# A change to a kernel

A Trainium2 kernel in raw Bass for eight cores. Each change is traced through the code before it is run; then its result is given, and at the end why.

## The inputs

From the reference program:

~~~python
D_MODEL = 1024
BATCH = 8
SEQ = 2048
DEPTH = 4
DEC_BATCH = 128
DEC_SEQ = 4
PAST_LEN = 16384
D_MIX = D_MODEL
D_POOL = D_MIX // 4
POOL_WINDOWS = (2, 4, 8, 16)
POOL_GROUPS = len(POOL_WINDOWS)
POOL_GC = D_POOL // POOL_GROUPS
POOL_PAST = max(POOL_WINDOWS) - 1
D_SCONV = (D_MIX - D_POOL) // 2
D_CCONV = D_MIX - D_POOL - D_SCONV
SCONV_K = 3
CCONV_K = 31
FFN_K = 3
D_FF = ((8 * D_MODEL // 3 + 127) // 128) * 128
D_IN = D_POOL + 3 * D_SCONV + 2 * D_CCONV
EPS = 1e-6
def setup_inputs(seed: int = 0) -> dict:
    key = jax.random.key(seed)
    ks = iter(jax.random.split(key, 32))
    def nrm(shape, s):
        return jax.random.normal(next(ks), shape, jnp.float32) * s
    return {
        "x_prompt": nrm((BATCH, SEQ, D_MODEL), 1.0),
        "x_sample": nrm((DEC_BATCH, DEC_SEQ, D_MODEL), 1.0),
        "c_prompt": nrm((BATCH, D_MODEL), 1.0),
        "c_sample": nrm((DEC_BATCH, D_MODEL), 1.0),
        "state_pool": nrm((DEPTH, DEC_BATCH, POOL_PAST, D_POOL), 1.0),
        "state_sconv": nrm((DEPTH, DEC_BATCH, SCONV_K - 1, D_SCONV), 1.0),
        "state_cconv": nrm((DEPTH, DEC_BATCH, CCONV_K - 1, D_CCONV), 0.5),
        "state_ffn": nrm((DEPTH, DEC_BATCH, FFN_K - 1, 2 * D_FF), 1.0),
        "w_ada": nrm((DEPTH, D_MODEL, 6 * D_MODEL), 0.5 * D_MODEL ** -0.5),
        "b_ada": nrm((DEPTH, 6 * D_MODEL), 0.01),
        "g_mix_pre": 1.0 + nrm((DEPTH, D_MODEL), 0.05),
        "g_mix_post": 1.0 + nrm((DEPTH, D_MODEL), 0.05),
        "g_ffn_pre": 1.0 + nrm((DEPTH, D_MODEL), 0.05),
        "g_ffn_post": 1.0 + nrm((DEPTH, D_MODEL), 0.05),
        "w_in": nrm((DEPTH, D_MODEL, D_IN), D_MODEL ** -0.5),
        "pool_w": nrm((DEPTH, POOL_GROUPS, POOL_GC, POOL_GC), POOL_GC ** -0.5),
        "pool_scale": 1.0 + nrm((DEPTH, D_POOL), 0.1),
        "sconv_w": nrm((DEPTH, SCONV_K, D_SCONV), SCONV_K ** -0.5),
        "cconv_w": nrm((DEPTH, CCONV_K, D_CCONV), CCONV_K ** -0.5),
        "cconv_b": nrm((DEPTH, D_CCONV), 0.01),
        "cln_g": 1.0 + nrm((DEPTH, D_CCONV), 0.05),
        "cln_b": nrm((DEPTH, D_CCONV), 0.01),
        "w_out": nrm((DEPTH, D_MIX, D_MODEL), D_MIX ** -0.5),
        "w_up": nrm((DEPTH, D_MODEL, 2 * D_FF), D_MODEL ** -0.5),
        "ffn_conv_w": nrm((DEPTH, FFN_K, 2 * D_FF), FFN_K ** -0.5),
        "w_down": nrm((DEPTH, D_FF, D_MODEL), D_FF ** -0.5),
    }
~~~

## The kernel

This version passes the check below. Parts that the changes do not touch are left out, as marked.

~~~python
import itertools
import numpy as np
import concourse.bass as bass
import concourse.mybir as mybir
from concourse.bass_utils import run_bass_kernel_spmd
F32 = mybir.dt.float32
BF16 = mybir.dt.bfloat16
AF = mybir.ActivationFunctionType
ALU = mybir.AluOpType
NCORES = 8
D = 1024
KC = 8
DEPTH = 4
SEQ = 2048
NS = 64
DP, DS, DC, DFF = 256, 384, 384, 2816
DIN = 2176
NFC = 44
NPAIR = 22
EPS = 1e-6
NPC = 512
NPIECE = SEQ // NPC
NCOL = NPC + NS
HP, HS, HC, HF = 15, 2, 30, 2
RPW = NPC + 28
OT_P, OT_S = 0, 2 * (HP + NS)
OT_C = OT_S + 3 * (HS + 32)
OT_F = OT_C + 3 * (HC + NS)
NOT = OT_F + NFC * (HF + 32)
PO = {}
_o = 0
for _n, _r in (("b_ada", 48), ("g_mix_pre", 8), ("g_mix_post", 8), ("g_ffn_pre", 8), ("g_ffn_post", 8),
               ("pool_scale", 2), ("sconv_w", 9), ("cconv_b", 3), ("cln_g", 3),
               ("cln_b", 3), ("ffn_conv_w", 132)):
    PO[_n] = _o
    _o += _r
# ... lines 37 to 43 stand in the diff
    return ("p", "s") if q == NPIECE - 1 else ("p",)
def ncols(seg):
    return NPC if seg == "p" else NS
class Done:
    def __init__(self, nc, name, known, step=1):
        self.sem, self.name, self.step, self.known = nc.alloc_semaphore(name), name, step, known
        self.value, self.made = 0, {}
    def inc(self, key):
        self.value += self.step
        self.made[key] = self.value
        return self.sem
    def at(self, key):
        if self.known is None:
            return self.made.get(key, self.step)
        return self.known[self.name][key]
class Queue:
    def __init__(self, engine):
        self.engine, self.past = engine, {}
    def wait_ge(self, done, key):
        v = done.at(key)
        if self.past.get(done.name, 0) < v:
            self.engine.wait_ge(done.sem, v)
            self.past[done.name] = v
class Banks:
    def __init__(self, banks):
        self.banks, self.last, self.of = list(banks), {}, {}
    def take(self, g):
        i = self.banks.pop(0)
        self.banks.append(i)
        before = self.last.get(i)
        self.last[i] = g
        return i, before
    def leave(self, i):
        self.banks.remove(i)
        return self.last[i]
def program(nc, known):
    def din(name, shape):
        return nc.dram_tensor(name, list(shape), F32, kind="ExternalInput").ap()
    def dout(name, shape):
        return nc.dram_tensor(name, list(shape), F32, kind="ExternalOutput").ap()
    xp_d = din("xp", [NPIECE, 128, KC * NPC])
    xs_d = din("xs", [128, KC * NS])
    cc_d = din("cc", [128, KC * 17])
    stp_d = din("st_pool", [DEPTH, 128, 2 * 16 * HP])
    sts_d = din("st_sconv", [DEPTH, 128, 3 * 16 * HS])
    stc_d = din("st_cconv", [DEPTH, 128, 3 * 16 * (HC + 4)])
    stf_d = din("st_ffn", [DEPTH, 128, NFC * 16 * HF])
    wada_d = din("w_ada", [DEPTH, 16, 128, KC * 384])
    pt_d = din("ptab", [128, DEPTH * NPT])
    cw_d = din("cconv_cw", [DEPTH, 128, 96 * 32])
    win_d = {name: din(f"w_in_{name}", [DEPTH, 128, KC * n]) for name, c0, n in WIN_PARTS}
    pw_d = din("pool_w", [2, 64, DEPTH * 2 * 64])
    wout_d = din("w_out", [DEPTH, KC, 128, KC * 128])
    wup_d = din("w_up", [DEPTH, NPAIR, 2, 128, KC * 128])
    wdn_d = din("w_down", [DEPTH, KC, 128, NPAIR * 128])
    gl_d = nc.dram_tensor("gated_rows", [3, 128, HC + NPC], BF16).ap()
    gls_d = nc.dram_tensor("gated_rows_s", [3, 128, 16 * (HC + 4)], BF16).ap()
    yp_d = dout("yp", [NPIECE, 128, KC * NPC])
    ys_d = dout("ys", [128, KC * NS])
# ... lines 103 to 109 stand in the diff
    def alloc(words):
        lo = top[0]
        top[0] += words
        assert top[0] <= nwords, top[0]
        return lo
    def at(lo, words, dt=F32):
        ap = arena[:, lo:lo + words]
        return ap if dt == F32 else ap.bitcast(dt)
    def new(words, dt=F32):
        return at(alloc(words), words, dt)
    def chunks(lo, n, dt):
        full = at(lo, n * (NCOL if dt == F32 else NCOL // 2), dt).rearrange("p (c n) -> p c n", c=n)
        return {"full": full, "p": [full[:, c, 0:NPC] for c in range(n)], "s": [full[:, c, NPC:NCOL] for c in range(n)],
                "sall": full[:, :, NPC:NCOL]}
    def prompt_chunks(n):
        full = new(n * NPC).rearrange("p (c n) -> p c n", c=n)
        return {"full": full, "p": [full[:, c, :] for c in range(n)]}
    X = [prompt_chunks(KC), chunks(alloc(KC * NCOL), KC, F32)]
    hm_lo = alloc(KC * NCOL // 2)
    hf_lo = alloc(KC * NCOL // 2)
    H = [chunks(hm_lo, KC, BF16), chunks(hf_lo, KC, BF16)]
    CAT = chunks(hf_lo, KC, BF16)
    AA = chunks(alloc(NPAIR * NCOL // 2), NPAIR, BF16)
    WR_lo = [alloc(WSLOT) for _ in range(NWS)]
    PT = new(DEPTH * NPT).rearrange("p (l n) -> p l n", l=DEPTH)
    DVA = [new(6 * KC * 17).rearrange("p (w c s) -> p w c s", w=6, c=KC) for _ in range(DEPTH)]
    ones_b = new(64, BF16)
    ones_f = new(128)
    invcnt = new(30).rearrange("p (c t) -> p c t", c=2)
    PW = new(DEPTH * 2 * 64, BF16).rearrange("p (l c n) -> p l c n", l=DEPTH, c=2)
    RS = [{"p": new(NPC)} for _ in range(2)]
    RS[1]["s"] = new(NS)
    SQ = new(NSQ * NPC // 2, BF16).rearrange("p (c n) -> p c n", c=NSQ)
    tn_lo = alloc(4 * NPC)
    TN = [at(tn_lo + i * NPC, NPC) for i in range(4)]
    TN2 = [at(tn_lo + i * 2 * NPC, 2 * NPC).rearrange("p (c n) -> p c n", c=2) for i in range(2)]
    HOT = new(16)
    HALO_P = [new(2 * HP).rearrange("p (c n) -> p c n", c=2) for _ in range(DEPTH)]
    HALO_S = [new(3 * HS).rearrange("p (c n) -> p c n", c=3) for _ in range(DEPTH)]
    HALO_C = [new(3 * HC // 2, BF16).rearrange("p (c n) -> p c n", c=3) for _ in range(DEPTH)]
# ... lines 150 to 192 left out
    for i in range(NACC):
        if i == 2:
            for _ in range(NUPB):
# ... lines 196 to 205 left out
    FF = chunks(ff_lo, KC, F32)
# ... lines 207 to 235 left out
    wh_in = [[Done(nc, f"wh_in{i}_{g}", known, 16) for g in range(2)] for i in range(NWS)]
    dones = [*gl_out, *gls_out, *rp_in, *rps_in, pe_done, act_done, dve_done, pt_in, cc_in, xs_in, *x_in[0], *x_in[1], *y_out, ys_out, stp_in, sts_in, stc_in, stf_in,
             *ot_out.values(), copied, pw_in, cw_in, *w_in,
             *[h for s in wh_in for h in s]]
    pe, act, dve, pool, sp = Queue(nc.tensor), Queue(nc.scalar), Queue(nc.vector), Queue(nc.gpsimd), Queue(nc.sync)
    wplan = []
    def plan_mod(l, blk):
        wplan.append((("ada", l, blk), wada_d[l, blk], KC, 384, ("mod", l, blk)))
    ada_at = {}
    def place(l, *places):
        for b, at_ in enumerate(places):
            ada_at.setdefault(at_, []).append((l, b))
    place(0, *[("start",)] * 6, *[("mix", -1)] * 2, *[("turn", -1)] * 6, ("up", 0, 0), ("up", 0, 1))
    place(1, *[("up", 0, j) for j in (3, 7, 11, 15, 19)], *[("mix", 0)] * 3, ("down", 0, 0), ("down", 0, 1),
          *[("up", 1, j) for j in (0, 2, 4, 6, 8, 10)])
    for l in (2, 3):
        t0 = 2 * l - 3
        place(l, ("up", t0, 14), ("up", t0, 18), *[("mix", t0)] * 2, ("down", t0, 0), ("down", t0, 1),
              *[("up", t0 + 1, j) for j in (3, 8, 13, 18)], ("mix", t0 + 1), ("down", t0 + 1, 0),
              *[("up", t0 + 2, j) for j in (0, 3, 6, 9)])
    def ada(*at_):
        return ada_at.get(at_, [])
    def unit(t):
        return UNITS[t] if 0 <= t < len(UNITS) else None
    def plan_down(u, mos):
        for mo in mos:
            wplan.append((("wd", *u, mo), wdn_d[u[0], mo], NPAIR, 128, ("o1", *u, mo, segs_of(u[1])[-1])))
    for b in ada("start"):
        plan_mod(*b)
    for t in range(-1, len(UNITS)):
        F, M = unit(t), unit(t + 1)
        if F:
            for j in range(NPAIR):
                wplan.append((("wu", *F, j), wup_d[F[0], j], KC, 256, ("u", *F, j, 1, segs_of(F[1])[-1])))
                for b in ada("up", t, j):
                    plan_mod(*b)
        if M:
            seg = segs_of(M[1])[-1]
            for name, c0, n in WIN_PARTS:
                wplan.append(((name, *M), win_d[name][M[0]], KC, n, (name, *M, n // 128 - 1, seg)))
# ... lines 276 to 282 stand in the diff
            for mo in range(KC):
                wplan.append((("wo", *M, mo), wout_d[M[0], mo], KC, 128, ("o0", *M, mo, seg)))
# ... lines 285 to 291 stand in the diff
    windex = {e[0]: i for i, e in enumerate(wplan)}
    def wview(key):
        i = windex[key]
        nk, n = wplan[i][2], wplan[i][3]
        return at(WR_lo[i % NWS], nk * n // 2, BF16).rearrange("p (k c) -> p k c", k=nk)
    def whalf(key, g):
        return at(WR_lo[windex[key] % NWS] + g * 512, 512, BF16).rearrange("p (k c) -> p k c", k=KC)
    norm_before = {}
    for stream in range(2):
        order = [(*u, which) for u in UNITS if u[1] % 2 == stream for which in ("pre0", "post0", "pre1", "post1")]
        norm_before.update(zip(order[1:], order))
    sq_order = []
    def squares_of(n, ks):
        if n:
            sq_order.extend((n, "p", k) for k in ks)
            if ks[-1] == KC - 1 and "s" in segs_of(n[1]):
                sq_order.extend([(n, "s", 0), None])
    for t in range(-1, len(UNITS)):
# ... lines 310 to 321 stand in the diff
            return SQ[:, sq_index[(n, seg, k)] % NSQ, :]
        return SQ[:, sq_index[(n, seg, 0)] % NSQ, k * NS:(k + 1) * NS]
    FREED_BY = {"mod": dve_done, "hb": act_done, "cg": dve_done, "bg": dve_done, "gb": act_done, "ga": dve_done, "up": act_done,
                "cv": act_done, "pm": act_done,  "ln1": dve_done, "ln2": dve_done, "o0": act_done, "o1": act_done, "u": act_done}
    def pe_program():
        def take(g):
            i, before = ring.take(g)
            ring.of[g] = bank[i]
            if before is not None:
                pe.wait_ge(FREED_BY[before[0]], ("free", before))
            return ring.of[g]
        def wait_weights(key):
            pe.wait_ge(w_in[windex[key] % NWS], key)
        def group(g, seg, nk, lhs, rhs, before=None):
            out = take(g)
            for k in range(nk):
                if before:
                    before(k)
                ins = nc.tensor.matmul(out[:, 0:ncols(seg)], lhsT=lhs(k), rhs=rhs(k), start=(k == 0), stop=(k == nk - 1))
            ins.then_inc(pe_done.inc(g), 1)
        def stat(n, k):
            pe.wait_ge(act_done, ("sq", n, "p", k))
            if k == 0 and n in norm_before:
                pe.wait_ge(act_done, ("ln", norm_before[n], "p"))
            nc.tensor.matmul(STAT[n[1] % 2]["p"], lhsT=ones_b, rhs=sq_buf(n, "p", k), start=(k == 0), stop=(k == KC - 1)
                             ).then_inc(pe_done.inc(("st", n, "p", k)), 1)
        def stat_s(n):
            if "s" not in segs_of(n[1]):
                return
            pe.wait_ge(act_done, ("sq", n, "s", 0))
            if "s" in segs_of(norm_before[n][1]):
                pe.wait_ge(act_done, ("ln", norm_before[n], "s"))
            else:
                before = ring.leave(6)
                pe.wait_ge(FREED_BY[before[0]], ("free", before))
            for k in range(KC):
                ins = nc.tensor.matmul(STAT[1]["s"], lhsT=ones_b, rhs=sq_buf(n, "s", k), start=(k == 0), stop=(k == KC - 1))
            ins.then_inc(pe_done.inc(("st", n, "s", 0)), 1)
        def mod_block(l, blk):
            wait_weights(("ada", l, blk))
# ... lines 362 to 368 left out
        def row(wname, sub, u, mo, nk, src, inside=None):
            wait_weights((wname, *u, mo))
            wv = wview((wname, *u, mo))
            for seg in segs_of(u[1]):
                group((f"o{sub}", *u, mo, seg), seg, nk, lambda k: wv[:, k, :], lambda k: src[seg][k], inside if seg == "p" else None)
# ... lines 374 to 379 left out
            return before
        def up_proj(t, F, M, P):
            l, q = F
            for j in range(NPAIR):
                for gv in range(2):
                    pe.wait_ge(wh_in[windex[("wu", l, q, j)] % NWS][gv], ("wu", l, q, j))
                    wv = whalf(("wu", l, q, j), gv)
                    for seg in segs_of(q):
                        before = h_ready(F, 1, seg) if j == 0 and gv == 0 else None
                        if P and seg == "p" and j == 0 and gv == 1:
                            before = lambda k: stat((*P, "post1"), 6) if k == 4 else None
                        if P and seg == "p" and j == 1 and gv == 0:
                            before = lambda k: stat((*P, "post1"), 7) if k == 0 else None
                        group(("u", l, q, j, gv, seg), seg, KC, lambda k: wv[:, k, :], lambda k: H[1][seg][k], before)
                if P and j == 1:
                    stat_s((*P, "post1"))
                if M and 7 <= j < 11:
                    stat((*M, "pre0"), 2 * (j - 7))
                    stat((*M, "pre0"), 2 * (j - 7) + 1)
                if M and j == 11:
                    stat_s((*M, "pre0"))
                for b in ada("up", t, j):
                    mod_block(*b)
        def mix_in(t, M):
            l, q = M
            segs = segs_of(q)
            def project(name, c, first=False):
                wait_weights((name, l, q))
                wv = wview((name, l, q))
                for seg in segs:
                    group((name, l, q, c, seg), seg, KC, lambda k: wv[:, k, c * 128:(c + 1) * 128], lambda k: H[0][seg][k],
                          h_ready(M, 0, seg) if first else None)
            for c in range(3):
                project("gb", c, first=(c == 0))
                project("ga", c)
            for ch in range(2):
                project("up", ch)
            for c in range(3):
                project("hb", c)
                project("cg", c)
# ... lines 420 to 425 stand in the diff
                    if seg == "p":
                        pe.wait_ge(rp_in[c], ("rp", l, q, c))
                    else:
                        pe.wait_ge(rps_in[c % 2], ("rps", l, c))
                    out = take(("cv", l, q, c, seg))
                    for i in range(8):
                        for g in range(4):
                            if seg == "p":
                                rhs = RP[c][:, g, 4 * i:4 * i + NPC]
                            else:
                                rhs = RPS[c % 2][:, g].rearrange("p (b j) -> p b j", j=HC + 4)[:, :, 4 * i:4 * i + 4]
                            ins = nc.tensor.matmul(out[32 * g:32 * g + 32, 0:ncols(seg)], lhsT=CW[:, (c * 4 + g) * 8 + i, :], rhs=rhs,
                                                   start=(i == 0), stop=(i == 7))
                    ins.then_inc(pe_done.inc(("cv", l, q, c, seg)), 1)
            for ch in range(2):
                pe.wait_ge(pw_in, ("pw", 1))
                for seg in segs:
                    pe.wait_ge(dve_done, ("pls", l, q, ch, seg))
                    group(("pm", l, q, ch, seg), seg, 1, lambda k: PW[:, l, ch, :],
                          lambda k: PLS[ch][:, 0:NPC] if seg == "p" else PLS[ch][:, NPC:NCOL])
        def layer_sums(M):
            l, q = M
            for seg in segs_of(q):
                o, n = (0, NPC) if seg == "p" else (NPC, NS)
                pe.wait_ge(dve_done, ("vs", l, q, 2, seg))
                group(("ln1", l, q, seg), seg, 1, lambda k: ones_f, lambda k: VS[:, o:o + n])
                pe.wait_ge(dve_done, ("vqs", l, q, 2, seg))
                group(("ln2", l, q, seg), seg, 1, lambda k: ones_f, lambda k: VQS[:, o:o + n])
        def mix_out(M, F):
            n = (*M, "post0")
            for seg in segs_of(M[1]):
                for c in range(2):
                    pe.wait_ge(act_done, ("cat", *M, c, seg))
                for c in range(2, 5):
                    pe.wait_ge(dve_done, ("cat", *M, c, seg))
                for c in range(5, 8):
                    pe.wait_ge(act_done, ("cat", *M, c, seg))
# ... lines 463 to 469 stand in the diff
            post1 = (*F, "post1") if F else None
            post0, pre1 = [(*M, which) if M else None for which in ("post0", "pre1")]
            if F:
# ... lines 473 to 518 stand in the diff
                stat_s(post1)
            elif M:
                stat(post0, KC - 1)
                stat_s(post0)
                for c in range(KC):
                    stat(pre1, c)
                stat_s(pre1)
                for b in ada("turn", t):
                    mod_block(*b)
        pe.wait_ge(dve_done, ("ones",))
        for b in ada("start"):
            mod_block(*b)
        for c in range(KC):
            stat((*UNITS[0], "pre0"), c)
        for t in range(-1, len(UNITS)):
            beside(t, unit(t), unit(t + 1), unit(t - 1))
    def act_program():
        def run(out, in_, func, **kw):
            return nc.scalar.activation(out=out, in_=in_, func=func, **kw)
        warmed = itertools.count()
        def warm(func):
            i = next(warmed) % 16
            run(HOT[:, i:i + 1], ones_f[:, 0:1], func)
        def square_free(n, seg, k):
            i = sq_index[(n, seg, k)]
            for key in sq_order[max(i - NSQ, 0):max(i - NSQ + 1, 0)]:
                if key:
                    act.wait_ge(pe_done, ("st", *key))
        def square_two(n, k):
            l, q, which = n
            x = X[q % 2]["full"]
            if l == 0 and which == "pre0":
                act.wait_ge(x_in[q % 2][k], ("x", q, k))
                act.wait_ge(x_in[q % 2][k + 1], ("x", q, k + 1))
            elif which == "pre0":
                act.wait_ge(dve_done, ("x", l - 1, q, 1, k + 1))
            else:
                act.wait_ge(dve_done, ("x", l, q, 0, k + 1))
            square_free(n, "p", k + 1)
            i = sq_index[(n, "p", k)] % NSQ
            run(SQ[:, i:i + 2, :], x[:, k:k + 2, 0:NPC], AF.Square).then_inc(act_done.inc(("sq", n, "p", k + 1)), 1)
            act_done.made[("sq", n, "p", k)] = act_done.value
        def square_samples(n, src):
# ... lines 562 to 571 left out
            i = sq_index[(n, "s", 0)] % NSQ
            run(SQ[:, i, :].rearrange("p (k n) -> p k n", k=KC), src["sall"], AF.Square).then_inc(act_done.inc(("sq", n, "s", 0)), 1)
        def root(n):
            for seg in segs_of(n[1]):
                act.wait_ge(pe_done, ("st", n, seg, KC - 1 if seg == "p" else 0))
                rs = RS[n[1] % 2][seg]
                if n in norm_before and seg in segs_of(norm_before[n][1]):
                    act.wait_ge(dve_done, ("rs_read", norm_before[n], seg))
                run(rs, STAT[n[1] % 2][seg], AF.Ln, bias=float(D * EPS)).then_inc(act_done.inc(("ln", n, seg)), 1)
            for seg in segs_of(n[1]):
                rs = RS[n[1] % 2][seg]
                act.wait_ge(act_done, ("ln", n, seg))
                run(rs, rs, AF.Exp, scale=-0.5).then_inc(act_done.inc(("rs", n, seg)), 1)
# ... lines 585 to 590 left out
        def row(u, sub, mo, dst):
            l, q = u
            n = (l, q, f"post{sub}")
            g = (f"o{sub}", l, q, mo, "p")
            act.wait_ge(pe_done, g)
            run(dst["p"][mo], ring.of[g], AF.Identity, scale=dvc(l, 3 * sub + 2, mo)).then_inc(act_done.inc(("y", n, mo, "p")), 1)
            square_free(n, "p", mo)
            run(sq_buf(n, "p", mo), ring.of[g], AF.Square).then_inc(act_done.inc(("sq", n, "p", mo)), 1)
            act_done.made[("free", g)] = act_done.value
            if "s" in segs_of(q):
                g = (f"o{sub}", l, q, mo, "s")
                act.wait_ge(pe_done, g)
                run(dst["s"][mo], ring.of[g][:, 0:NS], AF.Copy).then_inc(act_done.inc(("y", n, mo, "s")), 1)
                act_done.made[("free", g)] = act_done.value
                if mo == KC - 1:
                    square_samples(n, dst)
        def up_proj(F, M, P):
            l, q = F
            segs, first, last = segs_of(q), q == 0, q == NPIECE - 1
            def silu(j):
                nn = NCOL if "s" in segs else NPC
                gate = ACC[j % NACC][:, 0, 0:nn]
                act.wait_ge(dve_done, ("tap", l, q, 2 * j, segs[-1]))
                run(gate, gate, AF.Silu).then_inc(act_done.inc(("silu", l, q, j)), 1)
            for j in range(NPAIR):
                U, Us = UPB[j % NUPB]
                if j >= NUPB:
                    act.wait_ge(dve_done, ("tap", l, q, 2 * (j - NUPB) + 1, segs[-1]))
                if j >= NACC:
                    act.wait_ge(dve_done, ("a", l, q, j - NACC))
# ... lines 621 to 632 left out
                for gv in range(2):
                    i, ci = 2 * j + gv, j + gv * NPAIR
                    acc = ACC[j % NACC][:, gv]
# ... lines 636 to 656 left out
                if not last:
                    act.wait_ge(act_done, ("uc", l, q, 2 * j + 1))
                    run(HALO_F[l][:, j], U[:, :, NPC:NPC + HF], AF.Copy).then_inc(act_done.inc(("halo_j", l, q, j)), 1)
                    if j == NPAIR - 1:
                        act_done.made[("halo_f", l, q)] = act_done.value
                if P and j == 1:
                    root((*P, "post1"))
# ... lines 664 to 667 left out
                if M and j == 8 and "s" in segs_of(M[1]):
                    square_samples((*M, "pre0"), X[1])
                if M and j == 11:
                    root((*M, "pre0"))
                if M and 14 <= j < 18:
                    operand(M, 0, (2 * (j - 14), 2 * (j - 14) + 1))
            silu(NPAIR - 1)
        def mix_in(M, F):
            l, q = M
            segs = segs_of(q)
            def gate(name, i, c, func, scale=1.0):
                if i >= 2:
                    act.wait_ge(dve_done, ("gate_read", l, q, i - 2, segs[-1]))
                elif F:
                    act.wait_ge(dve_done, ("a", *F, NPAIR - 3))
                for seg in segs:
# ... lines 684 to 689 left out
            for ch in range(2):
                if ch:
                    act.wait_ge(dve_done, ("up_read", l, q, 0))
                elif F:
                    act.wait_ge(dve_done, ("a", *F, NPAIR - 1))
                for seg in segs:
                    g = ("up", l, q, ch, seg)
                    act.wait_ge(pe_done, g)
                    if seg == "p":
                        run(UPx[0][:, HP:HP + NPC], ring.of[g], AF.Copy).then_inc(act_done.inc(("free", g)), 1)
                    else:
                        run(UPx[1][:, :, HP:HP + 4], by4(ring.of[g][:, 0:NS]), AF.Copy).then_inc(act_done.inc(("free", g)), 1)
            def first_tap(c):
                Z, Zs = ZB[c % 2]
                if c == 2:
                    act.wait_ge(dve_done, ("cat", l, q, 2, segs[-1]))
                for seg in segs:
                    act.wait_ge(dve_done, ("z" if seg == "p" else "zs", l, q, c))
                    dst = CA[c % 2][:, 0:NPC] if seg == "p" else by4(CA[c % 2][:, NPC:NCOL])
                    run(dst, Z[:, 0:NPC] if seg == "p" else Zs[:, :, 0:4], AF.Identity, scale=pcol(l, "sconv_w", c)
                        ).then_inc(act_done.inc(("ca0", l, q, c, seg)), 1)
                if not last:
                    run(HALO_S[l][:, c, :], Z[:, NPC:NPC + HS], AF.Copy).then_inc(act_done.inc(("halo_s", l, q, c)), 1)
            last = q == NPIECE - 1
            for c in range(3):
                gate("hb", 3 + c, c, AF.Copy)
                if last:
                    first_tap(c)
                elif c:
                    first_tap(c - 1)
            if not last:
                first_tap(2)
            act.wait_ge(dve_done, ("cat", l, q, 4, segs[-1]))
            for c in range(3):
                for seg in segs:
                    g = ("cv", l, q, c, seg)
                    o, n = (0, NPC) if seg == "p" else (NPC, NS)
                    act.wait_ge(pe_done, g)
                    run(VB[:, c, o:o + n], ring.of[g][:, 0:n], AF.Identity, scale=0.5, bias=pcol(l, "cconv_b", c)
                        ).then_inc(act_done.inc(("vb", l, q, c, seg)), 1)
                    act_done.made[("free", g)] = act_done.value
                    act.wait_ge(act_done, ("vb", l, q, c, seg))
                    run(VQ[:, c, o:o + n], VB[:, c, o:o + n], AF.Square).then_inc(act_done.inc(("vq", l, q, c, seg)), 1)
            for ch in range(2):
                for seg in segs:
                    g = ("pm", l, q, ch, seg)
                    act.wait_ge(pe_done, g)
                    run(CAT[seg][ch], ring.of[g][:, 0:ncols(seg)], AF.Identity, scale=pcol(l, "pool_scale", ch)
                        ).then_inc(act_done.inc(("cat", l, q, ch, seg)), 1)
                    act_done.made[("free", g)] = act_done.value
        def layer_root(M):
            l, q = M
            for seg in segs_of(q):
                act.wait_ge(dve_done, ("lnv", l, q, seg))
                run(LNR[seg], LNR[seg], AF.Ln, bias=float(EPS)).then_inc(act_done.inc(("lnl", l, q, seg)), 1)
            for seg in segs_of(q):
                act.wait_ge(act_done, ("lnl", l, q, seg))
                run(LNR[seg], LNR[seg], AF.Exp, scale=-0.5).then_inc(act_done.inc(("lnr", l, q, seg)), 1)
        def swish(M):
            l, q = M
            for seg in segs_of(q):
                o, n = (0, NPC) if seg == "p" else (NPC, NS)
                for c in range(3):
                    act.wait_ge(dve_done, ("ln", l, q, c, seg))
                    run(CAT[seg][5 + c], VB[:, c, o:o + n], AF.Silu, bias=pcol(l, "cln_b", c), scale=pcol(l, "cln_g", c)
                        ).then_inc(act_done.inc(("cat", l, q, 5 + c, seg)), 1)
        def beside(F, M, P):
            if F:
                up_proj(F, M, P)
            if M:
                mix_in(M, F)
            else:
                for k in range(KC):
                    act.wait_ge(y_out[k], ("y", P[1], k))
            if F:
                row(F, 1, 0, FF)
            if M:
                warm(AF.Ln)
                layer_root(M)
                warm(AF.Silu)
                swish(M)
# ... lines 771 to 799 stand in the diff
                row(F, 1, 7, FF)
                if not M:
                    root((*F, "post1"))
        act.wait_ge(dve_done, ("ones",))
        act.wait_ge(pt_in, ("pt",))
        act.wait_ge(cc_in, ("cc",))
        run(CT, CIN.rearrange("p (k s) -> p k s", k=KC), AF.Silu).then_inc(act_done.inc(("ct",)), 1)
        for k in range(0, KC, 2):
            square_two((*UNITS[0], "pre0"), k)
        root((*UNITS[0], "pre0"))
        operand(UNITS[0], 0, range(KC))
        for t in range(-1, len(UNITS)):
            beside(unit(t), unit(t + 1), unit(t - 1))
    def dve_program():
        v = nc.vector
        def per_token_rs():
            return RS[1]["s"].unsqueeze(1).to_broadcast([128, KC, NS])
        t_s = at(tn_lo, KC * NS).rearrange("p (k n) -> p k n", k=KC)
        t_s4 = t_s.rearrange("p k (b j) -> p k b j", j=4)
        def pre_two(u, sub, k):
            l, q = u
            n = (l, q, f"pre{sub}")
            if k == 0:
                dve.wait_ge(act_done, ("rs", n, "p"))
            if k >= 4:
                dve.wait_ge(act_done, ("h", l, q, sub, k - 3))
            v.tensor_tensor(out=TN2[k // 2 % 2], in0=X[q % 2]["full"][:, k:k + 2, 0:NPC],
                            in1=RS[q % 2]["p"].unsqueeze(1).to_broadcast([128, 2, NPC]), op=ALU.mult
                            ).then_inc(dve_done.inc(("t", n, k + 1)), 1)
            dve_done.made[("t", n, k)] = dve_done.value
            dve_done.made[("rs_read", n, "p")] = dve_done.value
        def pre_samples(u, sub):
            l, q = u
            n = (l, q, f"pre{sub}")
            if "s" not in segs_of(q):
                return
            dve.wait_ge(act_done, ("rs", n, "s"))
            dve.wait_ge(act_done, ("h", l, q, sub, 5))
            v.tensor_tensor(out=t_s, in0=X[1]["sall"], in1=per_token_rs(), op=ALU.mult).then_inc(dve_done.inc(("ts", n, 0)), 1)
            dve_done.made[("rs_read", n, "s")] = dve_done.value
# ... lines 840 to 869 left out
        def post_samples(u, sub, src):
            l, q = u
            n = (l, q, f"post{sub}")
            if "s" not in segs_of(q):
# ... lines 874 to 919 left out
        def mix_in(t, M, F):
            l, q = M
            segs, first, last = segs_of(q), q == 0, q == NPIECE - 1
            if F:
                dve.wait_ge(dve_done, ("a", *F, NPAIR - 1))
# ... lines 925 to 970 left out
            for ch in range(2):
# ... lines 972 to 979 left out
                if "s" in segs:
# ... lines 981 to 985 left out
                for seg in segs:
# ... lines 987 to 1023 left out
            def gated(c):
                Z, Zs = ZB[c % 2]
                if c == 2:
                    dve.wait_ge(act_done, ("ca0", l, q, 0, segs[-1]))
                    dve.wait_ge(dve_done, ("ca", l, q, 0, segs[-1], 2))
# ... lines 1029 to 1040 left out
                if "s" in segs:
# ... lines 1042 to 1056 left out
            def tap(c, kk):
                Z, Zs = ZB[c % 2]
                for seg in segs:
# ... lines 1060 to 1067 left out
            def times_gate(c):
                for seg in segs:
# ... lines 1070 to 1097 left out
        def layer_norm(M):
            l, q = M
            segs = segs_of(q)
            dve.wait_ge(act_done, ("h", l, q, 0, KC - 1))
            for c in (1, 2):
                for seg in segs:
# ... lines 1104 to 1110 left out
            for seg in segs:
# ... lines 1112 to 1124 left out
            for seg in segs:
# ... lines 1126 to 1129 left out
            for seg in segs:
# ... lines 1131 to 1136 left out
            dve.wait_ge(dve_done, ("ln", l, q, 2, segs[-1]))
        def up_proj(t, F, M, P):
            l, q = F
            segs, first = segs_of(q), q == 0
# ... lines 1141 to 1144 left out
            if t:
                pe_last = UNITS[t - 1]
                dve.wait_ge(pe_done, ("o1", *pe_last, KC - 1, segs_of(pe_last[1])[-1]))
            def taps_of(j):
                U, Us = UPB[j % NUPB]
                for kk in (1, 0):
                    for gv in range(2):
                        i, ci = 2 * j + gv, j + gv * NPAIR
                        acc = ACC[j % NACC][:, gv]
                        wk = pcol(l, "ffn_conv_w", kk * NFC + ci)
                        for seg in segs:
# ... lines 1156 to 1163 left out
            def product(j):
                nn = NCOL if "s" in segs else NPC
                dve.wait_ge(act_done, ("silu", l, q, j))
                dve.wait_ge(dve_done, ("tap", l, q, 2 * j + 1, segs[-1]))
                v.tensor_tensor(out=AA["full"][:, j, 0:nn], in0=ACC[j % NACC][:, 0, 0:nn], in1=ACC[j % NACC][:, 1, 0:nn],
                                op=ALU.mult).then_inc(dve_done.inc(("a", l, q, j)), 1)
            for j in range(NPAIR):
                taps_of(j)
                if P and 1 < j <= 5:
                    if j == 2:
                        dve.wait_ge(act_done, ("h", l, q, 1, KC - 1))
                        if "s" in segs:
                            dve.wait_ge(dve_done, ("hs", l, q, 1))
                    post_scaled(P, 1, 2 * (j - 2), FF)
                if j:
                    product(j - 1)
                if P and 1 < j <= 5:
                    post_summed(P, 1, 2 * (j - 2), FF)
                if P and j == 6:
                    post_samples(P, 1, FF)
                if M and 12 <= j < 16:
                    if j == 12:
                        if P:
                            dve.wait_ge(dve_done, ("xs", *P, 1) if "s" in segs_of(P[1]) else ("x", *P, 1, KC - 1))
# ... lines 1188 to 1194 left out
            product(NPAIR - 1)
        def turn(t, M):
            segs = segs_of(M[1])
# ... lines 1198 to 1203 left out
            dve.wait_ge(dve_done, ("xs", *M, 0) if "s" in segs else ("x", *M, 0, KC - 1))
# ... lines 1205 to 1207 left out
        def beside(t, F, M, P):
# ... lines 1209 to 1216 left out
            if F and not M:
                post_all(F, 1, FF)
                post_samples(F, 1, FF)
# ... lines 1220 to 1239 left out
    def pool_program():
# ... lines 1241 to 1246 left out
        for i, (key, src, nk, n, _) in enumerate(wplan):
# ... lines 1248 to 1251 left out
            if key[0] == "wu" and key[3] == 16 and key[1:3] != UNITS[-1]:
                t = UNITS.index(key[1:3])
                if t:
                    pool.wait_ge(dve_done, ("x", *UNITS[t - 1], 1, KC - 1))
                    if "s" in segs_of(UNITS[t - 1][1]):
# ... lines 1257 to 1261 left out
            if key[0] == "wu" and key[2] == NPIECE - 2 and key[3] == 10:
                l = key[1]
                if l:
                    pool.wait_ge(act_done, ("acc", l - 1, NPIECE - 1, 2 * NPAIR - 1, "s"))
# ... lines 1266 to 1283 left out
    def sp_program():
# ... lines 1285 to 1293 left out
        def results(u):
            l, q = u
            for k in range(KC):
# ... lines 1297 to 1300 left out
                nc.sync.dma_start(out=yp_d[q, :, k * NPC:(k + 1) * NPC], in_=FF["p"][k]).then_inc(y_out[k].inc(("y", q, k)), 16)
# ... lines 1302 to 1349 left out
        def beside(t, F, M, P):
            if P and P[0] == DEPTH - 1:
                results(P)
            if F and F[1] == NPIECE - 1:
                sp.wait_ge(act_done, ("fst", F[0], NPAIR - 1, 1))
# ... lines 1355 to 1382 left out
def kernel(x_prompt, x_sample, c_prompt, c_sample, state_pool, state_sconv, state_cconv, state_ffn,
# ... lines 1384 to 1408 left out
    shared = {"ptab": ptab, "cconv_cw": cw.reshape(DEPTH, 128, 96 * 32),
# ... lines 1410 to 1412 left out
              "w_up": lay(f(w_up).reshape(DEPTH, KC, 128, 2, NPAIR, 128).transpose(0, 4, 3, 2, 1, 5)
                          ).reshape(DEPTH, NPAIR, 2, 128, KC * 128),
              "w_down": lay(f(w_down).reshape(DEPTH, NPAIR, 128, KC, 128).transpose(0, 3, 2, 1, 4)).reshape(DEPTH, KC, 128, NPAIR * 128)}
# ... lines 1416 to 1457 left out
~~~

## The check

Each version is built for the chip and then run in the instruction-level simulator with its race detector on. The run must end, and the outputs must be finite and agree with the reference within bounds. A version can fail by a data race, a semaphore race, a deadlock, NaN or inf, wrong values, a read of memory that it has not written, or a refusal by the build. The simulator fills memory that was never written with NaN and refuses most reads of bytes that still belong to an earlier tile.

## Change 1, to the kernel above

~~~diff
--- before.py
+++ after.py
@@ -37,7 +37,7 @@
 NPT = _o
 NWS = 5
 WSLOT = 1536
-NUPB, NACC, NSQ = 3, 4, 4
+NUPB, NACC, NSQ = 3, 4, 6
 WIN_PARTS = (("gb", 1792, 384), ("ga", 1408, 384), ("up", 0, 256), ("hb", 256, 384), ("cg", 1024, 384), ("bg", 640, 384))
 UNITS = [(l, q) for q0 in range(0, NPIECE, 2) for l in range(DEPTH) for q in (q0, q0 + 1)]
 def segs_of(q):
@@ -103,7 +103,7 @@
     ot_d = dout("o_tail", [DEPTH, 128, NOT])
     oop_d = dout("o_old_pool", [DEPTH, 128, 2 * 16 * HP])
     ooc_d = dout("o_old_cconv", [DEPTH, 128, 3 * 16 * (HC + 4)])
-    nwords = 53100
+    nwords = 53208
     arena = nc.alloc_sbuf_tensor("arena", [128, nwords], F32)
     psum = nc.alloc_psum_tensor("psum", [128, 4096], F32)
     top = [0]
@@ -276,7 +276,7 @@
         for b in ada("mix", t):
             plan_mod(*b)
         if F:
-            plan_down(F, range(2))
+            plan_down(F, range(3))
         for b in ada("down", t, 0):
             plan_mod(*b)
         if M:
@@ -285,7 +285,7 @@
         for b in ada("turn", t):
             plan_mod(*b)
         if F:
-            plan_down(F, range(2, 5))
+            plan_down(F, range(3, 5))
             for b in ada("down", t, 1):
                 plan_mod(*b)
             plan_down(F, range(5, KC))
@@ -310,12 +310,14 @@
         post1 = (*unit(t), "post1") if unit(t) else None
         pre0, post0, pre1 = [(*unit(t + 1), which) if unit(t + 1) else None for which in ("pre0", "post0", "pre1")]
         squares_of(pre0, range(KC))
-        squares_of(post1, range(2))
+        squares_of(post1, range(3))
+        sq_order.extend([None] if post1 else [])
         squares_of(post0, range(KC))
-        squares_of(pre1, range(4))
-        squares_of(post1, range(2, 4))
-        squares_of(pre1, range(4, KC))
-        squares_of(post1, range(4, KC))
+        squares_of(pre1, range(2))
+        squares_of(post1, range(3, 5))
+        squares_of(pre1, range(2, KC))
+        squares_of(post1, range(5, KC))
+        sq_order.extend([None] if post1 else [])
     sq_index = {key: i for i, key in enumerate(sq_order) if key}
     def sq_buf(n, seg, k):
         if seg == "p":
@@ -420,6 +422,9 @@
                 project("bg", c)
             for b in ada("mix", t):
                 mod_block(*b)
+        def mix_conv(M):
+            l, q = M
+            segs = segs_of(q)
             for c in range(3):
                 pe.wait_ge(cw_in, ("cw", l, q))
                 for seg in segs:
@@ -463,7 +468,7 @@
             for mo in range(KC):
                 row("wo", 0, M, mo, KC, CAT)
                 if F and mo == 0:
-                    stat((*F, "post1"), 1)
+                    stat((*F, "post1"), 2)
                 if mo:
                     stat(n, mo - 1)
         def beside(t, F, M, P):
@@ -473,46 +478,59 @@
                 up_proj(t, F, M, P)
             if M:
                 mix_in(t, M)
+            early = F and not (M and "s" in segs_of(M[1]))
             if F:
                 pe.wait_ge(dve_done, ("a", *F, NPAIR - 1))
-                row("wd", 1, F, 0, NPAIR, AA, lambda k: layer_sums(M) if M and k == 18 else None)
+            if early:
+                row("wd", 1, F, 0, NPAIR, AA)
+            if M:
+                mix_conv(M)
+            if F and not early:
+                row("wd", 1, F, 0, NPAIR, AA)
+            if F:
+                row("wd", 1, F, 1, NPAIR, AA, lambda k: layer_sums(M) if M and k == 18 else None)
+                stat(post1, 0)
+                row("wd", 1, F, 2, NPAIR, AA)
+                stat(post1, 1)
             elif M:
                 layer_sums(M)
-            if F:
-                row("wd", 1, F, 1, NPAIR, AA)
-                stat(post1, 0)
             for b in ada("down", t, 0):
                 mod_block(*b)
             if M:
                 mix_out(M, F)
             if F and M:
                 def last_sums(k):
-                    if k == 12:
+                    if k == 10:
                         stat(post0, KC - 1)
-                def first_half(k):
-                    if k == 11:
-                        for c in range(4):
-                            stat(pre1, c)
-                def second_half(k):
-                    if k == 8:
-                        stat(post1, 2)
+                def sums_01(k):
+                    if k == 16:
+                        stat(pre1, 0)
+                        stat(pre1, 1)
+                def sums_25(k):
+                    if k == 5:
+                        stat(pre1, 2)
+                        stat(pre1, 3)
+                    if k == 17:
                         stat(post1, 3)
-                        for c in range(4, KC):
-                            stat(pre1, c)
-                row("wd", 1, F, 2, NPAIR, AA, last_sums)
+                        stat(post1, 4)
+                        stat(pre1, 4)
+                        stat(pre1, 5)
+                def sums_67(k):
+                    if k == 6:
+                        stat(pre1, 6)
+                        stat(pre1, 7)
+                row("wd", 1, F, 3, NPAIR, AA, last_sums)
                 stat_s(post0)
-                row("wd", 1, F, 3, NPAIR, AA)
-                row("wd", 1, F, 4, NPAIR, AA, first_half)
+                row("wd", 1, F, 4, NPAIR, AA, sums_01)
                 for b in ada("down", t, 1):
                     mod_block(*b)
-                row("wd", 1, F, 5, NPAIR, AA, second_half)
+                row("wd", 1, F, 5, NPAIR, AA, sums_25)
+                row("wd", 1, F, 6, NPAIR, AA, sums_67)
                 stat_s(pre1)
-                row("wd", 1, F, 6, NPAIR, AA)
-                stat(post1, 4)
                 row("wd", 1, F, 7, NPAIR, AA)
                 stat(post1, 5)
             elif F:
-                for mo in range(2, KC):
+                for mo in range(3, KC):
                     row("wd", 1, F, mo, NPAIR, AA)
                     stat(post1, mo - 1)
                 stat(post1, KC - 1)
@@ -771,29 +789,28 @@
                 warm(AF.Ln)
             if F:
                 row(F, 1, 1, FF)
+                row(F, 1, 2, FF)
             if M:
                 act.wait_ge(act_done, ("cat", *M, 7, segs_of(M[1])[-1]))
                 for mo in range(KC):
                     row(M, 0, mo, MX)
                 root((*M, "post0"))
                 square_two((*M, "pre1"), 0)
+            if F:
+                row(F, 1, 3, FF)
+            if M:
                 square_two((*M, "pre1"), 2)
             if F:
-                row(F, 1, 2, FF)
-                row(F, 1, 3, FF)
+                row(F, 1, 4, FF)
             if M:
                 square_two((*M, "pre1"), 4)
                 square_two((*M, "pre1"), 6)
                 if "s" in segs_of(M[1]):
                     square_samples((*M, "pre1"), X[1])
-                if F:
-                    root((*M, "pre1"))
             if F:
-                row(F, 1, 4, FF)
                 row(F, 1, 5, FF)
             if M:
-                if not F:
-                    root((*M, "pre1"))
+                root((*M, "pre1"))
                 operand(M, 1, range(KC))
             if F:
                 row(F, 1, 6, FF)
~~~

### Trace

1. Hunks in order.
 - `NSQ` 4 to 6: SQ grows by 2 × 256 = 512 words, and every slot index becomes `% 6`.
 - `nwords` 53100 to 53208.
 - `wplan`: `plan_down` ranges become 3, then 3..4, then 5..7.
 - `sq_order`: post1 splits into 0..2, 3..4 and 5..7, with two extra `None` pads; pre1 splits into 0..1 and 2..7.
 - PE `mix_in` is cut: the cv and pm groups move into `mix_conv`.
 - `mix_out` issues `stat(post1, 2)` after wo 0.
 - PE `beside`: with `early`, wd 0 comes before `mix_conv`; the layer sums move into wd 1, wd 2 precedes `mix_out`, and stats are spread over wd 3..6.
 - ACT `beside`: `row(F,1,2)` comes before M's rows; rows 3, 4 and 5 interleave with the pre1 squares; `root(pre1)` follows row 5.

2. Space. 53208 words are 212832 bytes per partition, against about 208 KiB usable by the Trainium skill's SBUF page, leaving next to nothing. Whether `top` reaches exactly that cannot be formed, because many allocations are left out; the `assert` would decide it. Nothing printed shows an overrun.

3. Does `SQ[:, i:i + 2, :]` ever start at slot 5? With no samples in F or M, counting from a: pre0 at 0..7, post1 0..2 at 8..10, None 11, post0 12..19, pre1 0,1 at 20,21, post1 3,4 at 22,23, pre1 2..7 at 24..29, post1 5..7 at 30..32, None 33. The next unit starts at 34. A sample entry always adds itself and one `None`. Each pair therefore starts at an even index, and slots are 0, 2 or 4. In bounds.

4. Can a `None` hide a needed wait? `square_two` checks only slot k+1. Next pre0 4,5 sit at 38,39, whose predecessors are 32 (post1 7) and 33 (`None`), so no wait is made there. ACT's `root((*P, "post1"))` at j == 1 waits for `("st", n, "p", 7)`. The pre0 squares of `up_proj` are in lines left out after it. Their position within j is not visible, though PE first needs them at j = 7. For pre1 samples (s, None, then post1 5..7 and None), the next pre0 0,1 land on s, None; `root(pre1)` has waited for the sample stat earlier on the ACT queue. No fault is shown.

5. Weight order. Planned: mix parts, ada "mix", wd 0..2, ada "down" 0, wo 0..7, wd 3,4, ada "down" 1, wd 5..7. PE uses `mix_in` (parts, ada), wd 0, wd 1, wd 2, ada, `mix_out`, wd 3, wd 4, ada, wd 5, 6, 7. The two agree, so slot reuse keeps its order.

6. Stats against ACT for F = (0,0), M = (0,1). `stat(post1,2)` needs row F 2, which ACT runs before M's rows. `stat(post0,7)` at wd 3 k = 10 needs M row 7, already queued. pre1 0,1 at wd 4 k = 16 need only `root(post0)` and one square. In wd 5, k = 5 needs pre1 3, behind row F 3; k = 17 needs post1 4 and pre1 5, behind row F 4. pre1 6,7 at 28,29 reuse the slots of post1 3,4, whose stats come at k = 17 of wd 5, ahead of `sums_67`. These close in order.

7. PSUM ring: is there a bank for each group that PE opens before ACT can free one? `psum` is `[128, 4096]` F32, eight 2 KiB banks. `STAT[0]["p"]` and `STAT[1]["p"]` each take 512 fp32 columns, a bank each, and they accumulate while ring groups run. The ring therefore holds at most 6. At the first sample statistic, (0,3) pre0, `ring.leave(6)` removes another, leaving at most 5. `take` pops the oldest bank and waits for the `("free", before)` of its last group.

8. Trip F = (0,0), M = (0,1): `early` is true. PE opens o1 mo 0 p, cv 0, cv 1, cv 2, pm 0, pm 1: six groups, which fit a ring of 6. wd 1 is the seventh and waits for the release of o1 mo 0. ACT reaches that in `row(F, 1, 0, FF)` once `mix_in` has finished, and pm 1 is already issued. This trip can proceed if the ring has its full six.

9. Trip F = (0,2), M = (0,3): M has samples, so `early` is false and wd 0 follows the conv groups. `mix_in` on ACT frees cv and pm in PE's order. During wd 1, ln1 and ln2 for both segments may need wd 0's bank, which ACT frees in row 0 before `layer_root`. It closes.

10. Trip F = (0,3), M = (1,2). `UNITS` puts (1,2) after (0,3), and `segs_of(2)` is `("p",)`, so `early` is true. F has samples, so wd 0 opens two groups. The first sample statistic of (0,3), that of pre0, has run already, so the ring is at most 5 banks. PE takes: o1 mo 0 p (1), o1 mo 0 s (2), cv 0 (3), cv 1 (4), cv 2 (5). pm 0 is the sixth and wraps onto o1 mo 0 p's bank. `take` emits `pe.wait_ge(FREED_BY["o1"], ("free", ("o1",0,3,0,"p")))`, a wait on `act_done`.

11. Who posts that value? Only ACT's `row(F, 1, 0, FF)`: `act_done.made[("free", g)] = act_done.value`, after the Square. ACT's `beside` runs `mix_in(M, F)` first, and its last loop does `act.wait_ge(pe_done, g)` with g = `("pm", 1, 2, 0, "p")` before writing `CAT`. ACT's queue is strict FIFO by the Trainium skill's TensorE page, so row 0 cannot pass that wait. PE's matmuls run in program order, so pm 0 cannot pass its own wait. PE needs ACT's row 0; ACT needs PE's pm 0.

12. Could an escape exist? Does another instruction supply the count? `act_done` is raised only by ACT, and every increment issued before the pm wait is below the recorded value. A smaller ring would only stop sooner, and a larger one does not fit in eight banks with three held by STAT. In the earlier order, cv and pm preceded wd 0, so every group ahead of pm 0 had a release that ACT or DVE could reach without pm 0; moving wd 0 forward removed that.

13. Other places. `elif M: layer_sums(M)` still belongs to the second `if F`, so t = -1 runs `mix_conv`, then the sums. `row(F,1,2)` writes `FF["p"][2]` earlier; what shares `ff_lo` is in lines left out and is not judged.

14. Forecast: the PE/ACT cycle at F = (0,3), M = (1,2) holds on every schedule, since it rests on queue order and the bank count. No earlier race is shown by the printed lines. The remaining uncertainty is the unprinted arena total and the hidden bank table, which the eight-bank limit already bounds. A deadlock is expected.

Verdict before the run: it deadlocks (chance of passing: 5 in 100).

### Result

The version deadlocked.

~~~text
DeadlockException: Deadlock detected!
simulate(): machine quiescent with 5 timeline(s) still parked — deadlock:
  Core 0: PE waits for ACT, ACT waits for PE.
  Core 0: PE is stuck at I-12767 (EventSemaphore, just before kernel.py:342): act_done (Sem101) is 2351 and must be >= 2355. ACT I-25892 (Activation, kernel.py:555) would add 1, but comes 1 instruction after I-25891, where ACT is stuck; 1677 more instructions would add to it.
  Core 0: ACT is stuck at I-25891 (EventSemaphore, just before kernel.py:555): pe_done (Sem100) is 1317 and must be >= 1318. PE I-12768 (Matmult, kernel.py:342) would add 1, but comes 1 instruction after I-12767, where PE is stuck; 954 more instructions would add to it.
  Core 0: DVE is stuck at I-33526 (EventSemaphore, just before kernel.py:1132): pe_done (Sem100) is 1317 and must be >= 1320. PE I-12768 (Matmult, kernel.py:342) would add 1, but comes 1 instruction after I-12767, where PE is stuck; 954 more instructions would add to it.
  Core 0: PL is stuck at I-38045 (EventSemaphore, just before kernel.py:1300): pe_done (Sem100) is 1317 and must be >= 1323. PE I-12768 (Matmult, kernel.py:342) would add 1, but comes 1 instruction after I-12767, where PE is stuck; 954 more instructions would add to it.
  Core 0: SP is stuck at I-39203 (EventSemaphore, just before kernel.py:1338): dve_done (Sem102) is 2113 and must be >= 2263. DVE I-33527 (TensorScalarPtr, kernel.py:1132) would add 1, but comes 1 instruction after I-33526, where DVE is stuck; 1481 more instructions would add to it.
~~~

## Trying a fix

Steps 10 and 11 found this. PE awaits act_done 2355, the release by the Square in row 0; ACT, at 2351, awaits pe_done 1318, pm 0. A repair must keep wd 0 behind `mix_conv` when either unit has samples: `early` tests only M.

~~~diff
--- before.py
+++ after.py
@@ -479,5 +479,5 @@
             if M:
                 mix_in(t, M)
-            early = F and not (M and "s" in segs_of(M[1]))
+            early = F and not (M and "s" in segs_of(F[1]) + segs_of(M[1]))
             if F:
                 pe.wait_ge(dve_done, ("a", *F, NPAIR - 1))
~~~

With a ring of five, cv and pm now fill it first and ACT's `mix_in` releases all of it; wd 0 takes two banks, wd 1, ln1 and ln2 the other three, so none waits for row 0. The second wd 1 group waits for row 0, which is reachable. Early trips occur only with six banks. The earlier row 2 in trips where F has samples is unproved: FF's overlaps are left out. SQ pairs stay even-aligned. Passing is likely. Chance of passing: 85 in 100.

The patched version passed the check.

The pass bears out the cycle, and the check found no second fault in the patched version; that version was not run on a chip. The patch cures the cycle. It gives up the early wd 0 where F has samples and an M without samples follows. "A repair must" is too strong: ACT could also release the bank before waiting for pm 0. "Early trips occur only with six banks" is false: F = (3,3) without M is early too.

## Why change 1 failed

The deciding rule is the code's: `take` lets PE reuse a bank only after the `free` count of its last group, so the engine that posts that count must be able to reach it without the retaking group. Before the change the cv and pm groups stood ahead of wd 0. That ACT is strict FIFO and matmuls keep program order is stated by the Trainium skill's TensorE page. These are real semaphore waits, so a chip would hang too (not run).

The trace in hindsight. The forecast was right, by the right cause. Steps 10 and 11 decided it, with the ring count from step 7.

False, beside the result: step 6, "need only `root(post0)` and one square": `square_two` also waits for DVE, `("x", l, q, 0, k + 1)`. Step 13, "still belongs to the second `if F`": it now hangs on the third plain `if F:`.

The five-bank ring rested on an unprinted table; the result bears it out: the four missing counts, both `cat` writes among them, put the stop at pm 0, where a sixth bank would have moved it to pm 1. Step 2's arena doubt is settled: the build accepted it. Step 4 leaned on left-out ACT lines, and step 13 left `ff_lo` unjudged. The patched version keeps the square order and the earlier `row(F, 1, 2, FF)`, and its pass speaks only for the simulator.

To carry over. When a PE group is moved ahead of others in a shared PSUM ring, count the takes until its bank comes round again, with sample groups and any bank that has left the ring, and check that the releasing engine's FIFO reaches that release before it waits on the group doing the retaking or on any PE group behind it.
